# A change to a kernel

A Trainium2 kernel in raw Bass. Each change is traced through the code before it is run; then its result is given, and at the end why.

## The inputs

From the reference program:

~~~python
D_MODEL = 1024
BATCH = 1
SEQ = 1024
DEPTH = 1
DEC_BATCH = 1
DEC_SEQ = 64
PAST_LEN = 2048
CHUNK = 64
HEAD_DIM = 64
N_HEADS_A = 8
N_IDX_HEADS = 8
IDX_DIM = 64
TOPK_MAX = 256
N_HEADS_B = 8
N_KV_B = 2
GROUP_B = N_HEADS_B // N_KV_B
WINDOW = 128
WINDOW_CHUNKS = WINDOW // CHUNK
NUM_BUCKETS = 32
MAX_DISTANCE = 1024
D_FF = 4 * D_MODEL
EPS = 1e-6
Q_BLOCK = 128
NEG_INF = -1e30
WIDTH_A = N_HEADS_A * HEAD_DIM
WIDTH_B = N_HEADS_B * HEAD_DIM
SPLITS = (WIDTH_A, HEAD_DIM, HEAD_DIM, N_IDX_HEADS * IDX_DIM, IDX_DIM, N_IDX_HEADS,
          WIDTH_B, N_KV_B * HEAD_DIM, N_KV_B * HEAD_DIM, D_MODEL, D_MODEL)
IN_COLS = sum(SPLITS)
kernel_name = 'hybrid_stream_dsa_swa_step'
_drawn_inputs = setup_inputs
def setup_inputs(seed: int = 0) -> dict:
    key = jax.random.key(seed)
    ks = jax.random.split(key, 24)
    f32 = jnp.float32
    def nrm(k, shape, s):
        return jax.random.normal(k, shape, f32) * s
    w_c = min(WINDOW, PAST_LEN)
    return {
        'x_prompt': nrm(ks[0], (BATCH, SEQ, D_MODEL), 1.0),
        'x_sample': nrm(ks[1], (DEC_BATCH, DEC_SEQ, D_MODEL), 1.0),
        'cache_k_a': nrm(ks[2], (DEPTH, DEC_BATCH, PAST_LEN, HEAD_DIM), 1.0),
        'cache_v_a': nrm(ks[3], (DEPTH, DEC_BATCH, PAST_LEN, HEAD_DIM), 1.0),
        'cache_kidx': nrm(ks[4], (DEPTH, DEC_BATCH, PAST_LEN, IDX_DIM), 1.0),
        'cache_k_win': nrm(ks[5], (DEPTH, DEC_BATCH, w_c, N_KV_B, HEAD_DIM), 1.0),
        'cache_v_win': nrm(ks[6], (DEPTH, DEC_BATCH, w_c, N_KV_B, HEAD_DIM), 1.0),
        'c_prompt': nrm(ks[7], (BATCH, D_MODEL), 1.0),
        'c_sample': nrm(ks[8], (DEC_BATCH, D_MODEL), 1.0),
        'w_ada': nrm(ks[9], (DEPTH, D_MODEL, 6 * D_MODEL), 0.5 * D_MODEL ** -0.5),
        'b_ada': nrm(ks[10], (DEPTH, 6 * D_MODEL), 0.02),
        'g_norm1': 1.0 + nrm(ks[11], (DEPTH, D_MODEL), 0.05),
        'w_in': nrm(ks[12], (DEPTH, D_MODEL, IN_COLS), D_MODEL ** -0.5),
        'w_oa': nrm(ks[13], (DEPTH, WIDTH_A, D_MODEL), WIDTH_A ** -0.5),
        'w_ob': nrm(ks[14], (DEPTH, WIDTH_B, D_MODEL), WIDTH_B ** -0.5),
        'w_out': nrm(ks[15], (DEPTH, D_MODEL, D_MODEL), D_MODEL ** -0.5),
        'sinks': nrm(ks[16], (DEPTH, N_HEADS_B), 1.0),
        'rel_table': nrm(ks[17], (NUM_BUCKETS, N_HEADS_A + N_HEADS_B), 0.5),
        'g_norm2': 1.0 + nrm(ks[18], (DEPTH, D_MODEL), 0.05),
        'w_up': nrm(ks[19], (DEPTH, D_MODEL, D_FF), D_MODEL ** -0.5),
        'w_down': nrm(ks[20], (DEPTH, D_FF, D_MODEL), D_FF ** -0.5),
        'g_final': 1.0 + nrm(ks[21], (D_MODEL,), 0.05),
    }
def setup_inputs(seed=0):
    import zlib
    import numpy as np
    out = dict(_drawn_inputs(seed))
    spreads = {}
    factors = {'cache_k_a': 3.769,
     'cache_v_a': 3.176,
     'cache_kidx': 3.468,
     'sinks': 22.651,
     'rel_table': 4.677}
    for name, (base, spread) in spreads.items():
        noise = np.random.default_rng([zlib.crc32(name.encode()), seed]).standard_normal(out[name].shape)
        drawn = base * np.exp(spread * noise) if base else spread * noise
        out[name] = jnp.asarray(drawn.astype(out[name].dtype))
    for name, factor in factors.items():
        out[name] = (out[name] * factor).astype(out[name].dtype)
    return out
~~~

## The kernel

This version passes the check below. Parts that the changes do not touch are left out, as marked.

~~~python
from contextlib import ExitStack, contextmanager
import concourse.bass as bass
from concourse import mybir
F32 = mybir.dt.float32
F32R = mybir.dt.float32r
I32 = mybir.dt.int32
ALU = mybir.AluOpType
ACT = mybir.ActivationFunctionType
AX = mybir.AxisListType.X
P = 128
DM = 1024
SEQ = 1024
# ... lines 13 to 25 left out
KT = DM // P
# ... lines 27 to 79 left out
    units = []
# ... lines 81 to 115 left out
def hybrid_step(nc, x_prompt, x_sample, cache_k_a, cache_v_a, cache_kidx, cache_k_win, cache_v_win,
# ... lines 117 to 120 left out
    with ExitStack() as ctx:
        ARENA, ARENA_AT = 53200, 16512
        ctx.enter_context(nc.sbuf_tensor("arena", [P, ARENA], F32))
        def at(name, shape, dt, off):
            size = 1
            for s in shape[1:]:
                size *= s
            assert off + size <= ARENA, name
            return nc.alloc_sbuf_tensor_at(name, shape, dt, offset=ARENA_AT + 4 * off)
        A, B, C = 0, 2 * ACTW, 4 * ACTW
        W = 5 * ACTW
        S = W + 6 * 1024
# ... lines 133 to 143 left out
        ident = keep("ident", [P, P])
        swap_at = small[0]
        swap = keep("swap", [P, P])
        z_out_at = small[0]
        z_out = keep("z_out", [P, 2, TOK])
        modT = keep("modT", [P, 48, 2])
        gain1 = keep("gain1", [P, KT, 2])
        gain2 = keep("gain2", [P, KT, 2])
        vecT = keep("vecT", [P, 80])
        sig_c = keep("sig_c", [P, 16])
        siluT = keep("siluT", [P, 16])
# ... lines 155 to 191 left out
        x_tok = [at(f"x_tok{s}", [P, DM], F32, x_at) for s, x_at in
                 enumerate((C + 6144, C + 7168, B + 8192, B + 9216, z_out_at, z_out_at + 1024, C + 2048, C + 3072, C + 4096))]
# ... lines 194 to 218 left out
        q_hl = [at(f"q_hl{s}", [P, TOK], F32R, (B + 8640, B + 9728, W + 3264, W + 4352, B + 4480, B + 5568)[s])
                for s in range(6)]
        q_pair = [at(f"q_pair{s}", [P, P], F32R, (B + 10816, W + 5440, B + 6656)[s]) for s in range(3)]
        logit = [at(f"logit{s}", [P, 1024], F32, B + 10944 + 1024 * s) for s in range(3)]
        logit_b = [at(f"logit_b{s}", [P, 512], F32, B + 10944 + 512 * s) for s in range(4)]
        logit_s = at("logit_s", [P, SKEYS], F32, W)
        logit_w = at("logit_w", [P, 3 * CHUNK], F32, B + 6784)
        bias_m = [at(f"bias_m{s}", [P, 1024], F32, (z_out_at, z_out_at + 1024, W, W + 1024)[s]) for s in range(4)]
        probT = [at(f"probT{s}", [P, 4 * P], F32, B + (15168, 15680, 14016, 14528)[s]) for s in range(4)]
        y_tok = [at(f"y_tok{s}", [P, NT, P], F32, (B + 16192, W + 2112, B + 1152)[s]) for s in range(3)]
        y_hi = [at(f"y{b}_hi", [P, 4, TOK], F32R, A + ACTW * n) for n, b in enumerate("AB")]
        y_lo = [at(f"y{b}_lo", [P, 4, TOK], F32R, A + ACTW * n + 4352) for n, b in enumerate("AB")]
        kAS_hi = at("kAS_hi", [P, PAST], F32R, A + ACTW)
        kAS_lo = at("kAS_lo", [P, PAST], F32R, A + ACTW + 2048)
        biasS = at("biasS", [P, SKEYS], F32, A + ACTW + 4096)
        tok_raw = [at(f"tok_raw{m}", [P, (TOK, P + DEC, TOK)[m]], F32, B + (10944, 14208, 12032)[m]) for m in range(3)]
        kA_raw = at("kA_raw", [P, TOK], F32, B + 13120)
        cacheA = at("cacheA", [P, 16, 2, HD], F32, C + SEL_W)
        kB_hi = at("kB_hi", [P, 2, TOK], F32R, C)
        kB_lo = at("kB_lo", [P, 2, TOK], F32R, C + 2176)
        kBS_hi = at("kBS_hi", [P, 2, P], F32R, C + 4352)
# ... lines 240 to 246 stand in the diff
        kB_raw = at("kB_raw", [P, 2, TOK], F32, A + 15232)
        m_hi = at("m_hi", [P, KT, TOK], F32R, B)
        m_lo = at("m_lo", [P, KT, TOK], F32R, B + ACTW)
        gate = [at(f"gate{s}", [P, 2, TOK], F32, C + 2 * TOK * s) for s in range(2)]
        mixA = [at(f"mixA{s}", [P, 364], F32, C + 4352 + 368 * s) for s in range(2)]
        mixB = [at(f"mixB{s}", [P, 364], F32, C + 5088 + 368 * s) for s in range(2)]
        mixS = [at(f"mixS{s}", [P, 364], F32, C + 5824 + 368 * s) for s in range(2)]
        xT = at("xT", [P, KT, TOK], F32, C)
        h2_hi = at("h2_hi", [P, KT, TOK + 2], F32R, A)
        h2_lo = at("h2_lo", [P, KT, TOK + 2], F32R, A + KT * (TOK + 2))
        sq_sum = at("sq_sum", [P, TOK], F32, z_out_at)
        sq_tmp = at("sq_tmp", [P, TOK], F32, z_out_at + TOK)
        rstd_b = at("rstd_b", [P, TOK], F32, z_out_at + TOK)
        ones = at("ones", [P, P], F32, swap_at)
        u_hi = at("u_hi", [P, 4, TOK], F32R, B + 32)
        u_lo = at("u_lo", [P, 4, TOK], F32R, B + 32 + 4352)
        u_relu = at("u_relu", [P, 2, 368], F32, B + 8832)
        u_sq = at("u_sq", [P, 2, 368], F32, B + 9568)
        g_fin = at("g_fin", [P, DM], F32, B + 11016)
        y_sq = [at(f"y_sq{s}", [P, DM], F32, B + (12040, 15144)[s]) for s in range(2)]
        y_out = [at(f"y_out{s}", [P, DM], F32, B + 13064 + 1024 * s) for s in range(2)]
        fin_sq = at("fin_sq", [P, NT], F32, B + 15112)
        fin_rstd = at("fin_rstd", [P, NT], F32, B + 15128)
        psum = ctx.enter_context(nc.psum_tensor("psum", [P, 8, 512], F32))
        psum_w = psum[:, :, :].rearrange("p b c -> p (b c)")
        def bank(b, n=512, rows=slice(0, P)):
            return psum_w[rows, 512 * b:512 * b + n]
        zT = nc.dram_tensor("zT_scratch", (NTILE * P, TOK), F32, kind="Internal")
        xTd = nc.dram_tensor("xT_scratch", (DM, TOK), F32, kind="Internal")
        relF = nc.dram_tensor("rel_bias_scratch", (16, RELS), F32, kind="Internal")
        names = {}
        def sem(name):
            if name not in names:
                names[name] = ctx.enter_context(nc.semaphore(name))
            return names[name]
        block = ctx.enter_context(nc.Block())
        units = attention_units()
        NU = len(units)
        starts = [u["n"] + 1 for u in units if u["blk"] is None]
        starts = [0] + starts
        NA = starts[4]
        a_groups = units[NA - 1]["groups"][-1][0] + 1
# ... lines 289 to 295 stand in the diff
        def weighed_at(n):
            last = units[n - 1] if n else None
            out = [last] if last and n != NA and (last["br"] == "b" or last["blk"] is not None) else []
            if n < NA and units[n]["blk"] is None:
                out.append(units[n])
            return out
        def slot_of(g, before):
            return g % 2 + 2 * (before % 2) if g < a_groups else g % 2
        def buffer(u):
            if u["blk"] is None:
                return logit_s if u["br"] == "a" else logit_w
            return logit[ring(u)] if u["br"] == "a" else logit_b[ring(u)]
        def ring(u):
            return u["n"] % 3 if u["br"] == "a" else (u["n"] - NA) % 4
        def lane_at(u, lane):
            return (512 if u["br"] == "a" else 256) * lane
        def piece_at(u, piece):
            return 1024 * (piece % 2) if u["br"] == "a" else 512 * ((piece - through(NA)) % 4)
        def reuses(u, piece):
            return piece - (1 if u["br"] == "a" else 3)
        mix_free = [max(g // 2 + 1 for g, _, _ in units[NU - 1]["groups"] + units[NU - 2]["groups"] + units[NU - 3]["groups"]
# ... lines 317 to 336 left out
        for u in units[:NA]:
# ... lines 338 to 347 left out
        PER_PAIR = NPIECE // 4
        LAST_SAMPLE = max(n for n, p in enumerate(pieces) if p[0] == NSEL - 1)
        last_of = [max(n for n, p in enumerate(pieces) if p[0] == g) for g in range(NSEL)]
        def last_same(n):
            return max((m for m in range(n) if pieces[m][0] == pieces[n][0] and pieces[m][3] == pieces[n][3]), default=None)
        def steps_done(pr, m):
            first = KT if pr == 0 else 0
            return min(3 * KT, first + (3 * KT - first) * (m + 1) // PER_PAIR)
        beside_at = {}
        for pr in range(4):
            for g in range(3):
                m = min(m for m in range(PER_PAIR) if steps_done(pr, m) >= KT * (g + 1))
                beside_at.setdefault(PER_PAIR * pr + m + 1, []).append((pr, g))
        def q_groups(n):
            grp = pieces[n][0]
            last = TOK if grp == NSEL - 1 else P * (SEL_BLOCKS[grp] + 1)
            return 3 * (n // PER_PAIR) + next(g + 1 for g, (c0, w) in enumerate(GROUPS) if last <= c0 + w)
        def seq_spans(g):
            c0, n = GROUPS[g]
            return [(c0, n, 0)] if c0 + n <= SEQ else [(c0, SEQ - c0, 0), (SEQ, c0 + n - SEQ, 1)]
        REL_BANKS = [2, 3, 4, 5, 7]
# ... lines 369 to 376 stand in the diff
            spans = [(a - c0, e - c0, (SEQ - Q0) * odd + SEQ - e)]
            if c0 + n > SEQ:
                spans.append((SEQ - c0, n, 2 * (SEQ - Q0) + DEC * odd))
            return spans
        def sel_cols(n):
            if n < NSEL - 1:
                return slice(SEL_OFF[SEL_BLOCKS[n]], SEL_OFF[SEL_BLOCKS[n]] + P * (SEL_BLOCKS[n] + 1)), slice(0, P)
            return slice(SEL_SAMPLE, SEL_SAMPLE + SKEYS), slice(0, DEC)
        @block.sync
        def _(sp):
            jobs = Count()
            raw_in = sem("raw_in0"), sem("raw_in1")
            def twice(dst, make_src, signal):
                for half in range(2):
                    sp.dma_start(dst(slice(64 * half, 64 * half + 64)), make_src(half)).then_inc(signal, 16)
            sp.dma_start(ident[:, :], ident_in).then_inc(sem("ident_in"), 16)
            for src, r0, n in ((c_prompt, 64, 8), (c_sample, 72, 8), (b_ada, 0, 48), (g_norm1, 48, 8), (g_norm2, 56, 8)):
                sp.dma_start(vec_rows[r0:r0 + n, :], bass.AP(src.tensor, 0, [[P, n], [1, P]])).then_inc(sem("vec_in"), 16)
            sp.dma_start(onehot[:, :], onehot_in).then_inc(sem("table_in"), 16)
            sp.dma_start(table_sb[:, :], rel_table).then_inc(sem("table_in"), 16)
            sp.dma_start(swap[:, :], swap_in).then_inc(sem("swap_in"), 16)
# ... lines 398 to 442 left out
            rows = lambda ap: ap[0, 0].rearrange("(t p) d -> p t d", p=P)
            sp.wait_ge(sem("kidx_done"), 1)
            sp.dma_start(rows(kidx_p), kidx_tok[:, 0:NBLK, :]).then_inc(stored, 16)
# ... lines 446 to 495 left out
            for dst_p, dst_s, tok, c0 in ((k_a_p, k_a_s, kv_tok, 0), (v_a_p, v_a_s, kv_tok, HD)):
                sp.dma_start(rows(dst_p), tok[:, 0:NBLK, c0:c0 + HD]).then_inc(stored, 16)
# ... lines 498 to 521 left out
            sp.wait_ge(sem("y_done"), NA)
# ... lines 523 to 526 left out
            def load_ada_chunk(j):
                if j >= 2:
                    sp.wait_ge(sem("ada_used"), 4 + j - 1)
                sp.dma_start(ada_c[j % 2][:, :, :],
# ... lines 531 to 543 left out
            for j in range(NADA):
                load_ada_chunk(j)
                if j == 5:
                    for g, _ in units[NA - 1]["turn"]:
# ... lines 548 to 586 left out
        def _(pl):
# ... lines 588 to 590 left out
            pl.sem_inc(sem("w_split"), 2)
            def split(slot, dmas=1, fresh=False):
# ... lines 593 to 596 left out
                pl.sem_inc(sem("split_begun"), 1)
# ... lines 598 to 648 left out
            def mask_bias(u):
                for piece, c0, w in u["pieces"]:
# ... lines 651 to 654 left out
                    for lane, h in enumerate(u["heads"]):
                        c = lane_at(u, lane)
                        ins = pl.tensor_tensor(bias_m[bias_slot(k)][:, c:c + w], biasA[h % 2][:, SEQ - w:SEQ],
                                               selmask[:, m0:m0 + w], ALU.add)
                    ins.then_inc(sem("bias_masked"), 1)
                    made.next()
            def mask_sample(pair, half):
                c = (slice(0, 1056), slice(1056, SKEYS))[half]
                pl.wait_ge(sem("biasS_in"), 32 * (pair + 1))
                pl.tensor_tensor(biasS[:, c], biasS[:, c], selmask[:, SEL_SAMPLE + c.start:SEL_SAMPLE + c.stop], ALU.add)\
# ... lines 665 to 675 left out
            for u in units[:NA]:
# ... lines 677 to 694 left out
        def _(pe):
            uses = Count()
            jobs = Count()
            def group_product(slot, kt, wk, wc, a_hi, a_lo, ak, c0, n, b, first=False, ready=None):
# ... lines 699 to 701 left out
                for m, (k, a) in enumerate(zip(wk, ak)):
# ... lines 703 to 707 left out
                    if first and m == 0:
                        pe.wait_ge(sem("acc_full"), uses.n)
                        pe.sem_inc(sem("w_used"), 1)
# ... lines 711 to 720 left out
            pe.sem_inc(sem("w_used"), 1)
            pe.sem_inc(sem("acc_full"), 1)
            pe.wait_ge(sem("ident_in"), 16)
            pe.wait_ge(sem("vec_in"), 16 * 5)
            pe.transpose(bank(7, 80), vec_rows[:, :], ident[0:80, 0:80]).then_inc(sem("vec_turned"), 1)
# ... lines 726 to 734 left out
            def ada(n, in_count, slot, half):
# ... lines 736 to 738 left out
                for k in range(4 * half, 4 * half + 4):
                    ins = pe.matmul(bank(6 + slot, 512, slice(0, 2)), siluT[:, k::KT], ada_w[slot][:, k, :],
# ... lines 741 to 743 left out
            def turn_x(t):
# ... lines 745 to 748 left out
                for k in range(KT):
                    ins = pe.transpose(bank(0, 1024)[:, k * P:k * P + n], x_tok[t][0:n, k * P:k * P + P], ident[0:n, 0:n])
# ... lines 751 to 758 left out
            def turn_mod(c0, n, out_count):
                pe.wait_ge(sem("ada_out"), out_count)
                for m in range(n):
                    ins = pe.transpose(bank(6, 2 * m + 2)[:, 2 * m:2 * m + 2], mod_rows[:, (c0 + m) * P:(c0 + m + 1) * P],
                                       ident[0:2, 0:2])
                ins.then_inc(sem("mod_turned"), 1)
            turn_mod(0, 16, 1 + 4)
            def turn_normed(t):
# ... lines 767 to 770 left out
                for k in range(KT):
                    ins = pe.transpose(bank(2 + 2 * (t % 2), 1024)[:, k * P:k * P + n], x_tok[t][0:n, k * P:k * P + P],
                                       ident[0:n, 0:n])
                ins.then_inc(sem("xn_turned"), 1)
            def index_steps(u, g, ks):
                c0, n = GROUPS[g]
                for k in ks:
# ... lines 778 to 785 left out
                    if k == 0 and (u, g) in ((0, 0), (1, 2)):
                        pe.wait_ge(sem("acc_full"), uses.n)
                        pe.sem_inc(sem("w_used"), 1)
# ... lines 789 to 803 left out
            def turn_cache(m):
                for k in range(8):
                    ins = pe.transpose(bank(6, 1024)[:, k * P:k * P + P],
                                       cacheI[:, 8 * m + k, :, :].rearrange("p a d -> p (a d)"), ident[:, :])
# ... lines 808 to 819 left out
            for t in range(NT):
                n = P if t < NBLK else DEC
                ins = pe.transpose(bank(0, 1152, slice(0, n))[:, t * P:t * P + HD + 8], z_out[0:HD + 8, 0, t * P:t * P + n],
                                   ident[0:HD + 8, 0:HD + 8])
            ins.then_inc(sem("kidx_turned"), 1)
            def beside_step(pr, step):
# ... lines 826 to 838 left out
                if k == 0 and g == 0:
                    pe.wait_ge(sem("acc_full"), uses.n)
                    pe.sem_inc(sem("w_used"), 1)
# ... lines 842 to 883 left out
            def turn_tok(steps):
                for c, m, t in steps:
                    n = P if t < NBLK else DEC
                    t0 = (t - (NBLK - 1 if m == 1 else 0)) * P
                    ins = pe.transpose(bank(6, 1024, slice(0, n))[:, c:c + P], tok_raw[m][:, t0:t0 + n], ident[:, :])
# ... lines 889 to 957 left out
            def turn_probs(u, g, tiles):
# ... lines 959 to 961 left out
                for m, (lane, kb) in enumerate(tiles):
                    n, c = min(P, u["w"] - P * kb), lane_at(u, lane) + P * kb
                    ins = pe.transpose(bank(4 + s, 512, slice(0, n))[:, m * P:m * P + P], buffer(u)[:, c:c + n], ident[:, :])
# ... lines 965 to 968 left out
                last = -(-u["w"] // P) - 1
                for m, (lane, kb) in enumerate(tiles):
                    n = min(P, u["w"] - P * kb)
                    ins = pe.matmul(bank(6 + u["n"] % 2)[:, HD * lane:HD * lane + HD], probT[slot_of(g, before)][0:n, m * P:m * P + P],
                                    values(u, kb), start=(kb == 0), stop=(kb == last))
                ins.then_inc(sem(f"probT_used{s}"), 1)
            def turn_outputs(pair, part):
                pe.wait_ge(sem("y_done"), starts[pair + 1])
                for g, tl in units[starts[pair + 1] - 1]["turn"][part:part + 1]:
                    s, k = g % 2, g // 2
                    pe.wait_ge(sem(f"turn_read{s}"), k)
                    for m, t in enumerate(tl):
                        n = P if t < NBLK else DEC
                        ins = pe.transpose(bank(4 + s)[:, m * P:m * P + n], y_tok[pair_slot(pair)][0:n, t, :], ident[0:n, 0:n])
                    ins.then_inc(sem(f"turned{s}"), 1)
            def turn_outputs_a(n, pair, part):
                pe.wait_ge(sem("y_done"), n - 1)
                for m, t in enumerate(units[starts[pair + 1] - 1]["turn"][part][1]):
                    w = P if t < NBLK else DEC
                    ins = pe.transpose(bank(6 + n % 2)[:, (m + 1) * P:(m + 1) * P + w], y_tok[pair_slot(pair)][0:w, t, :],
                                       ident[0:w, 0:w])
# ... lines 990 to 999 stand in the diff
                    pe.wait_ge(sem("y_done"), u["n"] - 1)
                for pair, part in turned_after(u["n"]):
                    if pair < 3:
                        pe.wait_ge(sem("y_turn_read"), 3 * pair + part + 1)
                if u["n"] < 4:
                    pe.wait_ge(sem("kAS_lo_done"), u["n"] + 1)
                for k, (g, before, tiles) in enumerate(groups):
                    weigh(u, g, before, tiles)
                    if k + 2 < len(groups):
                        turn_probs(u, groups[k + 2][0], groups[k + 2][2])
            def turn_cacheA(r):
                if r >= 2:
                    pe.wait_ge(sem("y_done"), r - 1)
                for k in range(4):
                    ins = pe.transpose(bank(6 + r % 2)[:, k * P:k * P + P],
                                       cacheA[:, 4 * r + k, :, :].rearrange("p a d -> p (a d)"), ident[:, :])
                ins.then_inc(sem("cacheA_turned"), 1)
            logits(units[0])
            logits(units[1])
            logits(units[2])
            for u in units:
# ... lines 1021 to 1026 stand in the diff
                    turn_probs(u, g, tiles)
                if ahead(n):
                    logits(ahead(n))
                if n < 4:
                    turn_cacheA(n)
                for pair, part in turned_after(n):
                    if pair < 3:
                        turn_outputs_a(n, pair, part)
                for past in weighed_at(n):
                    weigh_all(past)
                for pair, part in turned_after(n):
                    if pair >= 3:
                        turn_outputs(pair, part)
                if n + 1 == NA:
                    pe.wait_ge(sem("kwin_in"), 32)
                    pe.wait_ge(sem("piece_biased"), through(NA))
                    for g in range(2):
                        ins = pe.transpose(bank(0)[:, g * P:g * P + P], kwin_d[:, g, :, :].rearrange("p a d -> p (a d)"), ident[:, :])
                    ins.then_inc(sem("kwin_turned"), 1)
                    pe.wait_ge(sem("kB_lo_done"), 2)
                    pe.wait_ge(sem("vwin_in"), 16)
                    logits(units[n + 1])
                    logits(units[n + 2])
                    logits(units[n + 3])
# ... lines 1051 to 1059 stand in the diff
            with loop(pe, 4, per_mix):
                for u in range(2):
                    start_job()
                    for g, (c0, n) in enumerate(GROUPS):
                        for br in range(2):
                            group_product(u, KT, range(4 * br, 4 * br + 4), slice(0, P), y_hi[br], y_lo[br], range(4),
                                          c0, n, 2 * g + br, first=(g == 0 and br == 0))
            with loop(pe, 4, dict(per)):
                for u in range(2):
                    start_job()
                    for g, (c0, n) in enumerate(GROUPS):
                        if u == 0:
                            pe.wait_ge(sem("mixed"), 6 + 22 + g)
                        group_product(u, KT, range(KT), slice(0, P), m_hi, m_lo, range(KT), c0, n, 3 * u + g, first=(g == 0))
            def spread_mean():
                pe.wait_ge(sem("sq_added"), 1 + KT)
                pe.wait_ge(sem("ones_ready"), 1)
                for m, (c0, n) in enumerate(MEAN_PARTS):
                    if m == 2:
                        pe.wait_ge(sem("sq_mean"), 2)
                    pe.matmul(bank(6 + m % 2, n), ones[:, :], sq_sum[:, c0:c0 + n], start=True, stop=True)\
# ... lines 1081 to 1105 left out
            for t in range(NT):
# ... lines 1107 to 1109 left out
                for k in range(KT):
                    ins = pe.transpose(bank(2 * (t % 4), 1024, slice(0, n))[:, k * P:k * P + P], xT[:, k, t * P:t * P + n], ident[:, :])
                ins.then_inc(sem("fin_turned"), 1)
        @block.scalar
        def _(ac):
# ... lines 1115 to 1117 left out
            ac.activation(sig_c[:, :], vecT[:, 64:80], ACT.Sigmoid).then_inc(sem("sig_done"), 1)
# ... lines 1119 to 1125 left out
            ac.sem_inc(sem("ada_out"), 1)
            ac.sem_inc(sem("bank_free"), NBANK)
            for s in range(2):
                ac.sem_inc(sem(f"z_stored{s}"), (32, 16)[s])
# ... lines 1130 to 1185 left out
            def q_idx_hi(pair, g, b):
                ac.wait_ge(sem("acc_full"), uses.next() + 1)
                for odd in range(2):
                    r = slice(64 * odd, 64 * odd + 64)
                    for a, e, o in q_spans(g, odd):
# ... lines 1191 to 1253 left out
            def probs(u):
                s = ring(u)
                ac.wait_ge(sem("biased"), u["n"] + 1)
                for lane in range(u["lanes"]):
                    x = buffer(u)[:, lane_at(u, lane):lane_at(u, lane) + u["w"]]
                    ins = ac.activation(x, x, ACT.Exp, bias=nmax[:, s, lane:lane + 1], accum_out=rsum[:, s, lane:lane + 1])
                if u["br"] == "b":
                    for lane in range(u["lanes"]):
                        sink = sink_b[:, u["heads"][lane]:u["heads"][lane] + 1] if u["blk"] is not None \
                            else sink_pair[:, u["pair"]:u["pair"] + 1]
                        ins = ac.activation(esink[:, s, lane:lane + 1], sink, ACT.Exp, bias=nmax[:, s, lane:lane + 1])
                ins.then_inc(sem("probs_made"), 1)
# ... lines 1266 to 1291 left out
            probs(units[0])
            probs(units[1])
            for u in units:
                n = u["n"]
                for g, before, tiles in u["groups"][:2]:
                    copy_turned(g, before, P * len(tiles))
                if exp_ahead(n):
                    probs(exp_ahead(n))
                if n < 4:
                    keys_hi(kAS_hi[:, 512 * n:512 * n + 512], bank(6 + n % 2), "cacheA_turned", n + 1, "kAS_hi_done")
                for g, before, tiles in u["groups"][2:]:
                    copy_turned(g, before, P * len(tiles))
                for pair in range(7):
                    for half in range(2):
                        if n == starts[pair] + (3 if n < NA else 1) + 3 * half:
                            q_hi(2 * pair + 2 + half)
                for pair, part in turned_after(n):
                    if pair < 3:
                        turn_hi_a(n, pair, part)
                    else:
                        turn_hi(pair, part)
                if n + 1 == NA:
                    ac.wait_ge(sem("kB_in"), 32)
                    keys_hi(kB_hi[:, :, :], kB_raw[:, :, :], "piece_made", through(NA), "kB_hi_done")
# ... lines 1316 to 1322 stand in the diff
            with loop(ac, 4, {mixes: 6, gates: 32}) as i:
                for u in range(2):
                    ac.wait_ge(sem(f"gate_in{u}"), gates.n + 32)
                    ac.activation(gate[u][:, :, :], gate[u][:, :, :], ACT.Sigmoid).then_inc(sem("gates_ready"), 1)
                    for g, (c0, n) in enumerate(GROUPS):
                        ac.wait_ge(sem("mix_summed"), mixes.next())
                        ac.activation(m_hi[:, bass.ds(i * 2 + u, 1), c0:c0 + n], mixS[(3 * u + g) % 2][:, 0:n].unsqueeze(1), ACT.Copy)\
                            .then_inc(sem("m_hi_done"), 1)
            sums = Count(GROUPS_BEFORE_OUT + NBANK)
            for m in range(KT):
                ac.wait_ge(sem("bank_free"), sums.next(3))
                if m == 0:
                    ac.wait_ge(sem("mod_done"), 2)
                    ac.activation(h2_hi[:, :, 0:2], modT[:, 24:32, :], ACT.Copy).then_inc(sem("h2_hi_done"), 1)
                ac.activation(h2_hi[:, m, 2:2 + SEQ], xT[:, m, 0:SEQ], ACT.Copy, scale=gain2[:, m, 0:1])
                ac.activation(h2_hi[:, m, 2 + SEQ:2 + TOK], xT[:, m, SEQ:TOK], ACT.Copy, scale=gain2[:, m, 1:2])\
                    .then_inc(sem("h2_hi_done"), 1)
                ac.wait_ge(sem("sq_added"), m + 1)
                ac.activation(sq_tmp[:, :], xT[:, m, :], ACT.Square).then_inc(sem("squared"), 1)
            for m, (c0, n) in enumerate(MEAN_PARTS):
                ac.wait_ge(sem("sq_mean"), m + 1)
# ... lines 1344 to 1371 left out
        def _(dv):
            chain = Count()
            uses = Count()
            def link(ins):
                ins.then_inc(sem("dve_step"), 1)
                dv.wait_ge(sem("dve_step"), chain.next())
            dv.wait_ge(sem("vec_turned"), 1)
            dv.tensor_copy(vecT[:, :], bank(7, 80)).then_inc(sem("vec_done"), 1)
            dv.wait_ge(sem("sig_done"), 1)
            dv.wait_ge(sem("vec_done"), 1)
            dv.tensor_tensor(siluT[:, :], vecT[:, 64:80], sig_c[:, :], ALU.mult).then_inc(sem("silu_done"), 1)
# ... lines 1383 to 1387 left out
            dv.sem_inc(sem("sink_ready"), 1)
            def mod_out(c0, n, by_s):
                for s in range(2):
                    link(dv.tensor_tensor(modT[:, c0:c0 + n, s], by_s[s], vecT[:, c0:c0 + n], ALU.add))
            def gain(dst, part, norm):
                for s in range(2):
                    ins = dv.scalar_tensor_tensor(dst[:, :, s], modT[:, 8 * part:8 * part + 8, s], 1.0,
                                                  vecT[:, norm:norm + 8], ALU.add, ALU.mult)
                    link(ins)
            def normalise_x(t):
                n = P if t < NBLK else DEC
                dv.wait_ge(sem("x_squared"), t + 1)
                dv.tensor_scalar(row_sq[0:n, t:t + 1], row_sq[0:n, t:t + 1], 1.0 / DM, EPS, ALU.mult, ALU.add)\
# ... lines 1401 to 1409 left out
            mod_out(0, 16, [bank(6, 32)[:, s::2] for s in range(2)])
            gain(gain1, 1, 48)
            dv.sem_inc(sem("mod_done"), 1)
            for t in range(NT):
# ... lines 1414 to 1418 left out
                for k in range(KT):
                    ins = dv.tensor_scalar(h_f[t % 2][:, k, 0:n], bank(2 + 2 * (t % 2), 1024)[:, k * P:k * P + n],
                                           gain1[:, k, s:s + 1], modT[:, k, s:s + 1], ALU.mult, ALU.add)
# ... lines 1422 to 1433 left out
            def q_idx_lo(pair, g, b):
                dv.wait_ge(sem("qI_hi"), qs.next())
                for odd in range(2):
                    r = slice(64 * odd, 64 * odd + 64)
                    for a, e, o in q_spans(g, odd):
                        ins = dv.tensor_tensor(qI_hl[pair % 2][64 - 64 * odd:P - 64 * odd, o:o + e - a], bank(b, 512, r)[:, a:e][:, ::-1],
# ... lines 1440 to 1442 left out
                dv.sem_inc(sem("bank_free"), 1)
# ... lines 1444 to 1450 left out
            for odd in range(2):
                dv.tensor_scalar(w_tok[64 - 64 * odd:P - 64 * odd, NBLK, 0:4], by_tile[0:DEC, NBLK, HD + odd:HD + 8:2], 8 ** -0.5,
# ... lines 1453 to 1456 left out
            dv.sem_inc(sem("kidx_done"), 1)
# ... lines 1458 to 1460 left out
            for n, (grp, h, col, c0, w) in enumerate(pieces):
# ... lines 1462 to 1470 left out
                else:
                    dv.wait_ge(sem("weighed"), last_same(n) + 1)
                    dv.scalar_tensor_tensor(out, relu_d[n % 2][:, 0:w], wt, out, ALU.mult, ALU.add).then_inc(sem("weighed"), 1)
# ... lines 1474 to 1478 left out
            link(dv.tensor_tensor(sc, sc, half_sum[0:DEC, :], ALU.add))
# ... lines 1480 to 1482 left out
            def count_reached(g, th, op=ALU.is_ge):
                c, r = sel_cols(g)
                return dv.tensor_scalar(count_dump[r, c], score[r, c], th[r, g:g + 1].bitcast(F32), None,
                                        op, ALU.add, accum_out=count[r, g:g + 1])
# ... lines 1487 to 1510 left out
            link(dv.tensor_scalar(key_low[:, :], key_low[:, :], 1.0, None, ALU.add))
            link(dv.tensor_scalar(key_carry[:, :], key_low[:, :], 16, None, ALU.logical_shift_right))
            link(dv.tensor_scalar(cand[:, :], key_bits[:, :], 16, None, ALU.logical_shift_right))
            link(dv.tensor_tensor(cand[:, :], cand[:, :], key_carry[:, :], ALU.add))
# ... lines 1515 to 1530 left out
            for g in range(NSEL):
# ... lines 1532 to 1536 left out
                link(dv.tensor_scalar(over[r, 0:w], score[r, c], th, None, ALU.is_gt, ALU.add, accum_out=count[r, g:g + 1]))
                link(dv.tensor_scalar(need[r, g:g + 1], count[r, g:g + 1], -1.0, float(TOPK), ALU.mult, ALU.add))
                link(dv.tensor_scalar(tie[r, 0:w], score[r, c], th, None, ALU.is_equal))
                link(dv.tensor_tensor_scan(rank[r, 0:w], tie[r, 0:w], tie[r, 0:w], 0.0, ALU.add, ALU.max))
                link(dv.scalar_tensor_tensor(tie[r, 0:w], rank[r, 0:w], need[r, g:g + 1], tie[r, 0:w], ALU.is_le, ALU.mult))
                dv.scalar_tensor_tensor(selmask[r, c], tie[r, 0:w], -1.0, over[r, 0:w], ALU.add, ALU.add)\
# ... lines 1543 to 1552 left out
            def denominator(u):
                s, L = ring(u), slice(0, u["lanes"])
                dv.wait_ge(sem("probs_made"), u["n"] + 1)
                if u["br"] == "b":
                    dv.tensor_tensor(den[:, s, L], rsum[:, s, L], esink[:, s, L], ALU.add).then_inc(sem("den_made"), 1)
            def inverse(u):
                s, L = ring(u), slice(0, u["lanes"])
                if u["br"] == "b":
                    dv.wait_ge(sem("den_made"), u["n"] - NA + 1)
                total = den if u["br"] == "b" else rsum
                dv.reciprocal(rden[:, s, L], total[:, s, L]).then_inc(sem("inverse_made"), 1)
            def biased(u, between=None):
                s, n = ring(u), u["n"]
                past = n - 3 if u["br"] == "a" else max(n - 4, NA - 1)
# ... lines 1567 to 1586 left out
                for m, (piece, c0, w) in enumerate(u["pieces"]):
                    dv.wait_ge(sem("piece_made"), piece + 1)
                    for lane, bias in enumerate(biases):
# ... lines 1590 to 1596 left out
                        ins = dv.tensor_tensor_reduce(out=buffer(u)[:, o:o + w], in0=psum_w[:, at_ps:at_ps + w],
                                                      in1=bias_here, scale=1.0, scalar=-3e38, op0=ALU.add,
# ... lines 1599 to 1621 left out
                    dv.wait_ge(sem("probT_used0"), free)
                dv.tensor_copy(probT[slot_of(g, before)][:, 0:n], bank(4, n)).then_inc(sem("turn_read0"), 1)
            def turn_lo_a(n, pair, part):
                dv.wait_ge(sem("y_turn_hi"), 3 * pair + part + 1)
                for at_ps, c0, w in y_spans(n, part):
                    ins = dv.tensor_tensor(blocks(y_lo[0][:, pair, c0:c0 + w], w), forward(psum_w[:, at_ps:at_ps + w], w),
                                           blocks(y_hi[0][:, pair, c0:c0 + w].bitcast(F32), w), ALU.subtract)
                ins.then_inc(sem("y_turn_read"), 1)
            def turn_lo(pair, part):
                br, m = divmod(pair, 4)
                for g, tl in units[starts[pair + 1] - 1]["turn"][part:part + 1]:
                    c0, n = tl[0] * P, min(4 * P, TOK - tl[0] * P)
                    dv.wait_ge(sem("turn_hi"), 3 * (pair - 3) + part + 1)
                    dv.tensor_tensor(blocks(y_lo[br][:, m, c0:c0 + n], n), forward(bank(4 + g % 2, n), n),
                                     blocks(y_hi[br][:, m, c0:c0 + n].bitcast(F32), n), ALU.subtract).then_inc(sem(f"turn_read{g % 2}"), 1)
            def normalised(u):
                n, s = u["n"], ring(u)
                pair = u["pair"] + 4 * (u["br"] == "b")
                y = y_tok[pair_slot(pair)]
                dv.wait_ge(sem("inverse_made"), n + 1)
                g, before, _ = u["groups"][-1]
# ... lines 1643 to 1649 stand in the diff
                        ins = dv.tensor_scalar(y[0:DEC, NBLK, HD * half:HD * half + HD], bank(6 + n % 2, HD, r),
                                               rden[r, s, 0:1], None, ALU.mult)
                elif u["lanes"] == 2:
                    ins = dv.tensor_tensor(y[:, u["blk"], :].rearrange("p (l d) -> p l d", l=2),
                                           bank(6 + n % 2, P).rearrange("p (l d) -> p l d", l=2),
                                           rden[:, s, :].unsqueeze(2).broadcast_to([P, 2, HD]), ALU.mult)
                else:
                    c = HD * (u["heads"][0] % 2)
                    ins = dv.tensor_scalar(y[:, u["blk"], c:c + HD], bank(6 + n % 2, HD), rden[:, s, 0:1], None, ALU.mult)
                ins.then_inc(sem("y_done"), 1)
            biased(units[0])
            biased(units[1])
            biased(units[2])
            for u in units:
                n = u["n"]
                for g, before, tiles in u["groups"][:2]:
                    copy_turned(g, before, P * len(tiles))
                denominator(u)
                if ahead(n):
                    biased(ahead(n), between=u)
                else:
                    inverse(u)
                if n < 4:
                    c = slice(512 * n, 512 * n + 512)
                    keys_lo(kAS_lo[:, c], bank(6 + n % 2), kAS_hi[:, c], "kAS_hi_done", n + 1, "kAS_lo_done")
                for g, before, tiles in u["groups"][2:]:
                    copy_turned(g, before, P * len(tiles))
                for pair, part in turned_after(n):
                    if pair < 3:
                        turn_lo_a(n, pair, part)
                for past in weighed_at(n):
                    normalised(past)
                for pair, part in turned_after(n):
                    if pair >= 3:
                        turn_lo(pair, part)
                if n + 1 == NA:
# ... lines 1686 to 1692 stand in the diff
                    biased(units[n + 1])
                    biased(units[n + 2])
                    biased(units[n + 3])
# ... lines 1696 to 1703 stand in the diff
            uses.n = 3 * 32
            mixes, gates = Count(), Count()
            with loop(dv, 4, {uses: 12, mixes: 6, gates: 2}) as i:
                for u in range(2):
                    dv.wait_ge(sem("gates_ready"), gates.next())
                    for g, (c0, n) in enumerate(GROUPS):
                        s = (3 * u + g) % 2
                        dv.wait_ge(sem("acc_full"), uses.next() + 1)
                        dv.tensor_tensor(mixA[s][:, 0:n], bank(2 * g, n), gate[u][:, 0, c0:c0 + n], ALU.mult)\
                            .then_inc(sem("bank_free"), 1)
                        dv.wait_ge(sem("acc_full"), uses.next() + 1)
                        dv.tensor_tensor(mixB[s][:, 0:n], bank(2 * g + 1, n), gate[u][:, 1, c0:c0 + n], ALU.mult)\
                            .then_inc(sem("bank_free"), 1)
                        dv.wait_ge(sem("bank_free"), uses.n + NBANK)
                        dv.tensor_tensor(mixS[s][:, 0:n], mixA[s][:, 0:n], mixB[s][:, 0:n], ALU.add)\
                            .then_inc(sem("mix_summed"), 1)
                        dv.wait_ge(sem("m_hi_done"), mixes.next())
                        dv.tensor_tensor(m_lo[:, bass.ds(i * 2 + u, 1), c0:c0 + n], mixS[s][:, 0:n].unsqueeze(1),
                                         m_hi[:, bass.ds(i * 2 + u, 1), c0:c0 + n].bitcast(F32), ALU.subtract)\
                            .then_inc(sem("mixed"), 1)
            dv.wait_ge(sem("xT_in"), 16)
            def add_scaled(m, part, g, b):
                c0, n = GROUPS[g]
                for a, w, s in seq_spans(g):
                    if isinstance(m, int):
                        x, gt = xT[:, m, a:a + w], modT[:, 8 * part + m, s:s + 1]
                    else:
                        x = xT[:, bass.ds(m, 1), a:a + w]
                        gt = modT[:, bass.ds(m + 8 * part, 1), s]
                    ps = bank(b, n)[:, a - c0:a - c0 + w]
                    ins = dv.scalar_tensor_tensor(x, ps if isinstance(m, int) else ps.unsqueeze(1), gt, x, ALU.mult, ALU.add)
# ... lines 1735 to 1737 left out
            for m in range(KT):
# ... lines 1739 to 1741 left out
                if m == 0:
                    dv.wait_ge(sem("h2_hi_done"), 1)
                    dv.tensor_tensor(h2_lo[:, :, 0:2], modT[:, 24:32, :], h2_hi[:, :, 0:2].bitcast(F32), ALU.subtract)\
# ... lines 1745 to 1753 left out
                dv.tensor_tensor(sq_sum[:, :], sq_sum[:, :], sq_tmp[:, :], ALU.add).then_inc(sem("sq_added"), 1)
            for m, (c0, n) in enumerate(MEAN_PARTS):
                dv.wait_ge(sem("sq_spread"), m + 1)
                dv.tensor_scalar(rstd_b[:, c0:c0 + n], bank(6 + m % 2, n), 1.0 / DM, EPS, ALU.mult, ALU.add).then_inc(sem("sq_mean"), 1)
# ... lines 1758 to 1768 left out
            with loop(dv, 8, {uses: 36, relus: 12}):
                for d in range(4):
                    for g, (c0, n) in enumerate(GROUPS):
# ... lines 1772 to 1779 left out
                        dv.sem_inc(sem("bank_free"), 1)
# ... lines 1781 to 1789 left out
            def fin_mean(t):
                n = P if t < NBLK else DEC
                dv.wait_ge(sem("fin_squared"), t + 1)
                dv.tensor_scalar(fin_sq[0:n, t:t + 1], fin_sq[0:n, t:t + 1], 1.0 / DM, EPS, ALU.mult, ALU.add)\
# ... lines 1794 to 1826 left out
~~~

## The check

Each version is built for the chip and then run in the instruction-level simulator with its race detector on. The run must end, and the outputs must be finite and agree with the reference within bounds. A version can fail by a data race, a semaphore race, a deadlock, NaN or inf, wrong values, a read of memory that it has not written, or a refusal by the build. The simulator fills memory that was never written with NaN and refuses most reads of bytes that still belong to an earlier tile.

## Change 1, to the kernel above

~~~diff
--- before.py
+++ after.py
@@ -240,7 +240,9 @@
         kBS_lo = at("kBS_lo", [P, 2, P], F32R, C + 4608)
         biasB = at("biasB", [P, 8, 2 * P], F32, C + SEL_W)
         ada_c = [at(f"ada_c{s}", [P, KT, P], F32, B + (2304, 12992)[s]) for s in range(2)]
-        ada_rows = at("ada_rows", [P, 8, P], F32, B + 14016)
+        silu_pad = at("silu_pad", [P, KT, 32], F32, z_out_at)
+        row_pick = at("row_pick", [P, 2], F32, z_out_at + 256)
+        ada_part = [at(f"ada_part{s}", [P, P], F32, z_out_at + 264 + P * s) for s in range(2)]
         biasBS = at("biasBS", [P, 4, 3 * CHUNK], F32, B)
         vwin = at("vwin", [P, P], F32, C + SEL_W + 2048)
         kwin_d = at("kwin_d", [P, 2, 2, HD], F32, W + 5568)
@@ -289,7 +291,7 @@
         def ahead(n):
             return units[n + 3] if n + 3 < (NA if n < NA else NU) else None
         def exp_ahead(n):
-            k = n + (2 if n < NA else 3)
+            k = n + 2
             return units[k] if k < (NA if n < NA else NU) else None
         def turned_after(n):
             return [(p - 1, n - starts[p] - 1) for p in range(1, 8) if 1 <= n - starts[p] <= 3]
@@ -369,8 +371,8 @@
         IDX_BANKS = {(0, 0): 6, (1, 0): 7, (0, 1): 0, (1, 1): 1, (0, 2): 4, (1, 2): 5}
         IDX_TILES = [T_QI + 1, T_QI + 2, T_QI + 3, T_KV]
         NADA = 4 * DM // P
-        def ada_out_at(j):
-            return bank(6 + (NA + j) % 2, 512, slice(0, 2))[:, 2 * P:3 * P]
+        def ada_out_at(j, rows=slice(0, P)):
+            return bank(6 + (NA + j) % 2, 512, rows)[:, 2 * P:3 * P]
         def q_spans(g, odd):
             c0, n = GROUPS[g]
             a, e = max(c0, Q0), min(c0 + n, SEQ)
@@ -990,10 +992,18 @@
                 ins.then_inc(sem("y_turned"), 1)
             def ada_chunk(j):
                 pe.wait_ge(sem(f"ada_c_in{j % 2}"), 16 * (j // 2 + 1))
+                if j == 0:
+                    pe.wait_ge(sem("silu_padded"), 1)
+                if j >= 2:
+                    pe.wait_ge(sem("ada_copied"), j - 1)
                 for k in range(KT):
-                    ins = pe.matmul(ada_out_at(j), siluT[:, k::KT], ada_c[j % 2][:, k, :],
-                                    start=(k == 0), stop=(k == KT - 1))
+                    ins = pe.matmul(ada_out_at(j, slice(32 * (k % 4), 32 * (k % 4) + 32)), silu_pad[:, k, :],
+                                    ada_c[j % 2][:, k, :], start=(k < 4), stop=(k >= 4))
                 ins.then_inc(sem("ada_used"), 1)
+            def turn_ada(j):
+                pe.wait_ge(sem("ada_copied"), j + 1)
+                pe.matmul(bank(7)[:, 3 * P + 2 * j:3 * P + 2 * j + 2], ada_part[j % 2][:, :], row_pick[:, :],
+                          start=True, stop=True).then_inc(sem("ada_turned"), 1)
             def weigh_all(u):
                 groups = u["groups"]
                 if u["n"] >= 2:
@@ -1021,6 +1031,8 @@
                 n = u["n"]
                 if 0 <= n - 1 - NA < NADA:
                     pe.wait_ge(sem("y_done"), n - 2)
+                    if n - 1 - NA:
+                        turn_ada(n - 2 - NA)
                     ada_chunk(n - 1 - NA)
                 pe.wait_ge(sem("probs_made"), n + 1)
                 for g, _, tiles in u["groups"][:2]:
@@ -1051,9 +1063,7 @@
             weigh_all(units[NU - 1])
             for part in range(3):
                 turn_outputs(7, part)
-            for m in range(8):
-                ins = pe.transpose(bank(6, 1024)[:, m * P:m * P + P], ada_rows[:, m, :], ident[:, :])
-            ins.then_inc(sem("ada_turned"), 1)
+            turn_ada(NADA - 1)
             for g, _ in units[NU - 1]["turn"]:
                 pe.wait_ge(sem(f"turn_read{g % 2}"), g // 2 + 1)
             per_mix = {jobs: 2, uses: 12}
@@ -1316,7 +1326,6 @@
                     keys_hi(kBS_hi[:, :, :].rearrange("p g k -> p (g k)"), bank(0, 2 * P), "kwin_turned", 1, "kB_hi_done")
                     probs(units[n + 1])
                     probs(units[n + 2])
-                    probs(units[n + 3])
             for part in range(3):
                 turn_hi(7, part)
             mixes, gates = Count(), Count()
@@ -1643,7 +1652,9 @@
                 dv.wait_ge(sem(f"probT_used{g % 2}"), before + 1)
                 j = n - NA
                 if 0 <= j < NADA:
-                    dv.tensor_copy(ada_rows[32 * (j % 4):32 * (j % 4) + 2, j // 4, :], ada_out_at(j))
+                    if j >= 2:
+                        dv.wait_ge(sem("ada_turned"), j - 1)
+                    dv.tensor_copy(ada_part[j % 2][:, :], ada_out_at(j)).then_inc(sem("ada_copied"), 1)
                 if u["blk"] is None:
                     for half in range(2):
                         r = slice(64 * half, 64 * half + 64)
@@ -1686,7 +1697,14 @@
                     keys_lo(kB_lo[:, :, :], kB_raw[:, :, :], kB_hi[:, :, :], "kB_hi_done", 1, "kB_lo_done")
                     keys_lo(kBS_lo[:, :, :].rearrange("p g k -> p (g k)"), bank(0, 2 * P),
                             kBS_hi[:, :, :].rearrange("p g k -> p (g k)"), "kB_hi_done", 2, "kB_lo_done")
-                    link(dv.memset(ada_rows[:, :, :], 0.0))
+                    link(dv.memset(silu_pad[:, :, :], 0.0))
+                    for s in range(2):
+                        ins = dv.tensor_copy(silu_pad[:, :, s:s + 1], siluT[:, KT * s:KT * s + KT].unsqueeze(2))
+                    link(ins)
+                    link(dv.tensor_tensor(row_pick[:, :], ident[:, 0:2], ident[:, 32:34], ALU.add))
+                    link(dv.tensor_tensor(row_pick[:, :], row_pick[:, :], ident[:, 64:66], ALU.add))
+                    link(dv.tensor_tensor(row_pick[:, :], row_pick[:, :], ident[:, 96:98], ALU.add))
+                    dv.sem_inc(sem("silu_padded"), 1)
                     dv.wait_ge(sem("biasB_in"), 16)
                     link(dv.memset(biasB[64:P, :, 3 * CHUNK:4 * CHUNK], NEG))
                     link(dv.memset(biasB[0:64, :, 0:CHUNK], NEG))
@@ -1696,8 +1714,8 @@
             normalised(units[NU - 1])
             for part in range(3):
                 turn_lo(7, part)
-            dv.wait_ge(sem("ada_turned"), 1)
-            mod_out(16, NADA, [bank(6, 1024)[:, s::32] for s in range(2)])
+            dv.wait_ge(sem("ada_turned"), NADA)
+            mod_out(16, NADA, [bank(7)[:, 3 * P + s:3 * P + 2 * NADA:2] for s in range(2)])
             gain(gain2, 4, 56)
             dv.sem_inc(sem("mod_done"), 1)
             dv.sem_inc(sem("mixed"), 6)
~~~

### Trace

1. Hunks in order.
- Arena: `ada_rows` goes; `silu_pad` [P,8,32], `row_pick` [P,2] and `ada_part0/1` [P,128] arrive at `z_out_at` +0, +256, +264, +392.
- `exp_ahead` becomes n+2 in both phases; the third up-front `probs(units[n + 3])` on ScalarE goes.
- `ada_out_at` takes a row slice, by default all 128 partitions, columns 256:384 of bank 6 or 7.
- `ada_chunk`: eight 32-column matmuls spread over four quadrants; waits on `silu_padded` and `ada_copied`.
- New `turn_ada(j)`: a matmul into bank 7, columns 384+2j, incrementing `ada_turned`.
- PE loop calls `turn_ada(n - 2 - NA)` before `ada_chunk(n - 1 - NA)`; the eight tail transposes become `turn_ada(NADA - 1)`.
- `normalised`: the copy goes into `ada_part[j % 2]` and increments `ada_copied`, with a wait on `ada_turned`.
- VectorE setup builds `silu_pad` and `row_pick`, then increments `silu_padded`.
- VectorE tail waits `ada_turned` at NADA and reads bank 7.

2. Space. 2*128 + 2, padded to 264, plus 256 ends at 520 words past `z_out_at`. `z_out` holds 2*TOK words, so this fits. Other printed names there are `bias_m0`, an `x_tok` and, later, `sq_sum`. `bias_m0` is used in the "a" phase, and VectorE's own reads of it come before the memset, with the wait on `inverse_made` in `normalised` between them. `sq_sum` belongs to the later mean; its writes follow the `ada_turned` wait on VectorE, which follows PE's last read. No printed overlap in time is left.

3. Does the arithmetic hold? `siluT[:, k::KT]` selects columns k and k+8; the setup copies `siluT[:, KT * s:KT * s + KT]` to `silu_pad[:, :, s]`, so `silu_pad[:, k, 0:2]` holds the same pair, with zeros in columns 2:32. k=0 and k=4 both go to rows 0:32, k=3 and k=7 to rows 96:128. `start=(k < 4)` puts first_mm on the first matmul of each quadrant, and k=4..7 accumulate. The Trainium skill's PSUM page says the clear covers the bank times the quadrants written, so four groups open at once in different quadrants are independent. `row_pick[p, s]` is one at p = s, 32+s, 64+s, 96+s, so `turn_ada` sums the four partials: out[m, s]. The values are right.

4. Does the full-quadrant clear hurt another accumulation? `ada_chunk(n - 1 - NA)` uses bank 6+(n-1)%2, the bank of unit n-1, whose weighing comes later in iteration n. `turn_ada` clears bank 7 before `ada_chunk` starts its group. PE issues these in order with no group left half-done, and cleared bits leave data alone, so columns 384:448 of bank 7 (32 pairs) survive to the tail.

5. `ada_part` slots. VectorE at j=2 waits `ada_turned` >= 1, i.e. `turn_ada(0)` done; at j=31 it waits 30, `turn_ada(29)`. PE's `turn_ada(j)` waits `ada_copied` >= j+1. `turn_ada(j-2)` sits in iteration NA+j, before the weighing of unit NA+j in iteration NA+j+1, so there is no cycle. `turn_ada(0..30)` run in the loop and 31 at the tail, making 32 increments, matching `wait_ge(sem("ada_turned"), NADA)`.

6. `exp_ahead`. At n+1 == NA ScalarE does units NA and NA+1; iteration NA does NA+2. `probs(n+2)` needs `biased` n+3; VectorE does `biased(n+2)` one iteration before. PE in iteration n needs `probs_made` n+1, made two iterations earlier. The counts meet; no deadlock on the printed lines.

7. Operands of `turn_ada`: fp32 stationary [128,128], moving [128,2], output [128,2] within one bank; legal. The `ada_chunk` outputs start at partitions 0, 32, 64, 96, the legal column tiles. `silu_padded` follows linked VectorE steps and precedes PE's j=0 use. `row_pick` is covered by it too.

8. Who else touches bank 7 while `turn_ada` writes it? In iteration n PE passes `pe.wait_ge(sem("y_done"), n - 2)`, which means units 0..n-3 are normalised. Unit n-2 is not included. Then `turn_ada(n-2-NA)` waits only `ada_copied` >= n-1-NA. That increment is on `dv.tensor_copy(ada_part[j % 2][:, :], ada_out_at(j)).then_inc(sem("ada_copied"), 1)` in `normalised(units[n-2])`, and it is followed on VectorE by the read `bank(6 + n % 2, P)` (n there being the unit's own number) that makes `y_tok` and increments `y_done`.

9. Numbers. If unit NA+1 is the odd one, j=1, the bank of unit NA+1 is 7. PE is in iteration NA+3: it waits `y_done` >= NA+1 (units through NA), then `ada_copied` >= 2. VectorE's copy for j=1 completes, `ada_copied` becomes 2, and VectorE goes on to the multiply reading bank 7 columns 0:128 on all partitions. PE at the same time writes bank 7 columns 386:388 on all partitions. If NA is odd, the same happens at j=0 in iteration NA+2. Every second j of the loop repeats it; for even units the VectorE read is in bank 6 and there is no conflict.

10. Is there a transitive order? The first wait that needs unit n-2's `y_done` is `pe.wait_ge(sem("y_done"), u["n"] - 1)` in `weigh_all`, for unit n in iteration n+1, as u-1 then counts units through n-2. That is after `turn_ada`. `turn_outputs` waits `starts[pair + 1]`, at most n-2 when it ran in iteration n-1. The `probs_made` wait stands after `turn_ada`, and comes from ScalarE running ahead. Nothing closes it.

11. Does a different column matter? The Trainium skill's PSUM page says a TensorE write and a VectorE read in one bank and quadrant collide even at disjoint columns, and the hardware does not arbitrate. The kernel's own guards are by bank: `y_turn_read` is awaited before weighing although those columns start at P.

12. The tail is clean: VectorE reads bank 7 after all 32 turns, and mixing products use banks 0 to 5.

13. Weighing: arithmetic, slots and counts hold; the one fault is bank 7, written by `turn_ada` while VectorE's `normalised` of an odd unit still reads it, unordered in every second iteration. The forecast is a PSUM bank conflict reported as a data race.

Verdict before the run: it fails with a data race (chance of passing: 10 in 100).

### Result

The version failed with a data race.

~~~text
PsumBankConflict: PSUM bank conflict (core 0): PE WRITE(psum) and the earlier DVE READ(psum) both use PSUM bank 7, partitions 0-31, and nothing orders them: the earlier instruction is DVE instruction #1153 and engine PE is only synchronized with DVE instructions through #1152.
Prior Instruction I-10934 : DVE TensorTensor out=[dt.float32@y_tok0_168_set+128:[[1152, 128], [1, 128]]] in=[dt.float32@psum_set+3584:[[4096, 128], [1, 128]], dt.float32@rden_86_set+2:[[8, 128], [1, 2], [0, 64]]] op=AluOpType.mult  update:S[y_done]++1
Current Instruction I-4817 :  PE Matmult wait:S[ada_copied]>=2 out=[dt.float32@psum_set+3970:[[4096, 128], [1, 2]]] in=[dt.float32@row_pick_191_set:[[2, 128], [1, 2]], dt.float32@ada_part1_193_set:[[128, 128], [1, 128]]] start_tensor_calc=True stop_tensor_calc=True tile_size=(128, 128) tile_position=(0, 0)  update:S[ada_turned]++1
~~~

## Trying a fix

Steps 8 to 10 found it: PE holds `ada_copied` >= 2, through DVE #1152, while #1153, the multiply reading bank 7 and raising `y_done`, is free. `turn_ada(j)` needs `y_done` at NA + j + 1; placing it there covers every call, the tail included.

~~~diff
--- before.py
+++ after.py
@@ -1003,4 +1003,5 @@
             def turn_ada(j):
                 pe.wait_ge(sem("ada_copied"), j + 1)
+                pe.wait_ge(sem("y_done"), NA + j + 1)
                 pe.matmul(bank(7)[:, 3 * P + 2 * j:3 * P + 2 * j + 2], ada_part[j % 2][:, :], row_pick[:, :],
                           start=True, stop=True).then_inc(sem("ada_turned"), 1)
~~~

Unit NA + j is normalised in VectorE's iteration NA + j + 1, from products PE issued in that same iteration, and PE waits one iteration later, so no cycle appears. Earlier bank 7 readers precede that `y_done` on VectorE. The tail's count does not exceed NU. What remains is a second fault hidden behind this one, likely only in left-out lines that reuse the `z_out_at` words. Chance of passing: 86 in 100.

The patched version passed the check.

The run bears out the cause and the counts: no race, no deadlock, right values; the patched version was not run on a chip. The patch cures the fault and keeps the whole change. It orders more than the fault needs: for even j unit NA + j is read from bank 6, so the new wait is not needed there, and in the tail `turn_outputs(7, part)` has already waited for every unit. Raising the loop head's `pe.wait_ge(sem("y_done"), n - 2)` to n - 1 would likely serve too, untested. The remark on reuse of the `z_out_at` words was a guess at left-out lines.

## Why change 1 failed

The Trainium skill's PSUM page gives the rule: a TensorE write and a VectorE read of one bank and quadrant at the same time collide even at disjoint columns, raise `PSUM_COLLISION` and mostly corrupt the read. A chip would be harmed whenever the two overlap in time (not run). Before the change the turning transposes stood in the tail, behind the `y_done` wait of `turn_outputs(7, part)`; inside the loop `ada_chunk` wrote bank 6 or 7 only after the loop-head wait had covered the last reader of the bank it wrote.

The trace in hindsight. The forecast was right, and steps 8 to 10 decided it. Step 10 names the wrong first wait. Wherever the conflict occurs, unit n-2's `y_done` is already awaited by the loop-head `pe.wait_ge(sem("y_done"), n - 2)` of iteration n+1, which stands before that iteration's `weigh_all`, and by `turn_outputs` at the end of iteration n when n is `starts[pair + 1] + 1`. Both still come after `turn_ada` of iteration n, so the step's conclusion holds. The result settles the parity left open in step 9: j=1 and bank 7 mean NA is even. The race came first, so the failing run alone does not confirm steps 3 to 6; the patched version keeps that arithmetic and those counts unchanged and passes. Step 2 rested partly on left-out lines.

To carry over. When a matmul is given a new PSUM target, list every other engine that may still read or write that bank in the same quadrants, and check for each that the awaited increment comes from its last such access or from something ordered after it, not from an earlier copy by the same engine.
